# A change to a kernel

A Trainium2 kernel in raw Bass. Each change is traced through the code before it is run; then its result is given, and at the end why.

## The inputs

From the reference program:

~~~python
D_MODEL = 1024
BATCH = 1
SEQ = 512
DEPTH = 1
D_MIX = D_MODEL
D_HGRN = D_MIX // 2
HGRN_HEAD_DIM = 128
HGRN_HEADS = D_HGRN // HGRN_HEAD_DIM
HGRN_CHUNK = 64
D_ATTN = D_MIX - D_HGRN
ATTN_HEAD_DIM = 64
ATTN_HEADS = D_ATTN // ATTN_HEAD_DIM
DILATED_PATTERNS = ((128, 1), (512, 4), (2048, 16))
D_IN_PROJ = 4 * D_HGRN + 3 * D_ATTN
N_EXPERTS = 32
TOP_K = 4
D_EXPERT = D_MODEL
SWIGLU_ALPHA = 1.702
SWIGLU_LIMIT = 7.0
MOE_BLOCK = 128
NORM_EPS = 1e-6
kernel_name = 'hymba_hgrn2_dilated_moe_block'
_drawn_inputs = setup_inputs
def setup_inputs(seed: int = 0) -> dict:
    key = jax.random.key(seed)
    ks = jax.random.split(key, 16)
    f32 = jnp.float32
    nrm = lambda k, shape, scale: jax.random.normal(k, shape, f32) * scale
    return {
        'x': jax.random.normal(ks[0], (BATCH, SEQ, D_MODEL), f32),
        'norm1_g': 1.0 + nrm(ks[1], (DEPTH, D_MODEL), 0.02),
        'w_in': nrm(ks[2], (DEPTH, D_MODEL, D_IN_PROJ), D_MODEL ** -0.5),
        'hgrn_lb_logits': nrm(ks[3], (DEPTH + 1, D_HGRN), 0.5),
        'hgrn_norm_g': 1.0 + nrm(ks[4], (DEPTH, D_HGRN), 0.02),
        'attn_norm_g': 1.0 + nrm(ks[5], (DEPTH, D_ATTN), 0.02),
        'w_out': nrm(ks[6], (DEPTH, D_MIX, D_MODEL), D_MIX ** -0.5),
        'norm2_g': 1.0 + nrm(ks[7], (DEPTH, D_MODEL), 0.02),
        'router_w': nrm(ks[8], (DEPTH, D_MODEL, N_EXPERTS), D_MODEL ** -0.5),
        'router_b': nrm(ks[9], (DEPTH, N_EXPERTS), 0.01),
        'w_up': nrm(ks[10], (DEPTH, N_EXPERTS, D_MODEL, 2 * D_EXPERT), D_MODEL ** -0.5),
        'b_up': nrm(ks[11], (DEPTH, N_EXPERTS, 2 * D_EXPERT), 0.01),
        'w_down': nrm(ks[12], (DEPTH, N_EXPERTS, D_EXPERT, D_MODEL), D_EXPERT ** -0.5),
        'b_down': nrm(ks[13], (DEPTH, N_EXPERTS, D_MODEL), 0.01),
        'final_norm_g': 1.0 + nrm(ks[14], (D_MODEL,), 0.02),
    }
def setup_inputs(seed=0):
    import zlib
    import numpy as np
    out = dict(_drawn_inputs(seed))
    spreads = {}
    factors = {'hgrn_norm_g': 3.163, 'b_up': 8.0, 'b_down': 8.0, 'final_norm_g': 2.872}
    for name, (base, spread) in spreads.items():
        noise = np.random.default_rng([zlib.crc32(name.encode()), seed]).standard_normal(out[name].shape)
        drawn = base * np.exp(spread * noise) if base else spread * noise
        out[name] = __import__('jax').numpy.asarray(drawn.astype(out[name].dtype))
    for name, factor in factors.items():
        out[name] = (out[name] * factor).astype(out[name].dtype)
    return out
~~~

## The kernel

This version passes the check below. Parts that the changes do not touch are left out, as marked.

~~~python
import math
from contextlib import ExitStack
import numpy as np
import concourse.bass as bass
from concourse import mybir
F32 = mybir.dt.float32
F32R = mybir.dt.float32r
I32 = mybir.dt.int32
ALU = mybir.AluOpType
ACT = mybir.ActivationFunctionType
AX = mybir.AxisListType
P = 128
SEQ = 512
TT = SEQ // P
D = 1024
DK = D // P
HALF = D // 2
HH = 4
AH = 8
DH = HALF // AH
CH = 32
NCH = SEQ // CH
NE = 32
TOPK = 4
NF = 2 * D
EPS = 1e-6
ALPHA = 1.702
LIMIT = 7.0
SILU_LIMIT = ALPHA * LIMIT / (1.0 + math.exp(-ALPHA * LIMIT))
PATTERNS = ((128, 1), (512, 4), (2048, 16))
MAXX = 16
NEG = -1e30
RAW = 12
SPL = 6
UPC = DK
DNC = DK // 2
NC = UPC + DNC
PH = P // 2
PAIRS = (NE - 4) // 2
SMALLS = (NE - 2) // 2
# ... lines 41 to 51 left out
        count = np.zeros((P, P))
# ... lines 53 to 69 left out
def hybrid_moe_block(nc, x, norm1_g, w_in, lb_logits, hgrn_g, attn_g, w_out, norm2_g, router_w,
# ... lines 71 to 73 left out
    w_up, b_up, w_down, b_down = w_up[0], b_up[0], w_down[0], b_down[0]
    out = out[0]
    normed_dram = nc.dram_tensor("normed_rows", (SEQ + P, D), F32, kind="Internal").ap()
    acc_dram = nc.dram_tensor("residual_rows", (SEQ + P, D), F32, kind="Internal").ap()
    ctx = ExitStack()
    with ctx:
        sems = {}
        def S(name):
            if name not in sems:
                sems[name] = ctx.enter_context(nc.semaphore(name))
            return sems[name]
        top = [16512]
        def at(name, shape, dt=F32):
            size = int(np.prod(shape[1:])) * 4
            t = nc.alloc_sbuf_tensor_at(name, shape, dt, offset=top[0])
            top[0] += -(-size // 32) * 32
            return t
        CW = max(b for _, b in where.values())
        C = at("shape_consts", [P, CW])
        def cst(name):
            a, b = where[name]
            return C[:, a:b]
        ident, ones = cst("ident"), cst("ones")
# ... lines 97 to 104 left out
        CNT = at("counts_i", [P, 2 * MAXX + 8], I32)
        rb_row = at("rb_row", [1, NE])
        shared = top[0]
        def over(name, shape, offset, dt=F32):
            return nc.alloc_sbuf_tensor_at(name, shape, dt, offset=offset)
        X = at("x_rows", [P, TT, D])
        ht0 = top[0]
        HT = at("h_T", [P, DK, SEQ])
        wb0 = top[0]
        Wb = at("w_buf", [P, 2, DK, 512])
        fk0 = top[0]
        F = at("f_T", [P, HH, SEQ])
        K = at("k_T", [P, HH, SEQ])
        Q = at("q_T", [P, HH, SEQ])
        g0 = top[0]
        G = at("gate_T", [P, HH, SEQ])
        v0 = top[0]
        V = at("v_rows", [P, TT, HALF])
        AQ = at("aq_T", [P, 4, SEQ])
        AK = at("ak_T", [P, 4, SEQ])
        AV = at("av_rows", [P, TT, HALF])
        oa0 = top[0]
        OA = at("attn_rows", [P, TT, HALF])
        rw_sb = at("router_w_sb", [P, DK, NE])
        hg0 = top[0]
        QE = at("q_mid", [P, 2, SEQ])
        KE = at("k_mid", [P, 2, SEQ])
        QB = at("q_start", [P, 2, SEQ])
        KD = at("k_end", [P, 2, SEQ])
        B = at("log_decay", [P, SEQ])
        DD = at("decay_to_mid", [P, SEQ])
        DE = at("decay_to_end", [P, SEQ])
        KDT = at("k_end_rows", [P, 2, TT, P])
        A = at("intra_T", [P, 2, TT, P])
        ST = at("states", [P, NCH, P])
        R = at("o_norm", [P, SEQ])
        RM = at("o_mean", [P, SEQ])
        RN = at("o_newton", [P, SEQ])
        SQ = at("o_sq", [P, SEQ])
        vec_rows = at("vec_rows", [24, P])
        HX = over("h_high", [P, DK, SEQ], ht0, F32R)
        HL = over("h_low", [P, DK, SEQ], shared, F32R)
        WPH = over("w_in_high", [P, 4, DK, P], wb0, F32R)
        WPL = over("w_in_low", [P, 4, DK, P], wb0 + 16384, F32R)
        WPR = over("w_in_raw", [P, 2, DK, P], oa0)
        XN = over("x_scaled", [P, TT, D], fk0)
        junk = over("x_sq", [P, D], g0)
        ZR = over("zero_rows", [P, D], hg0)
        E = over("scores", [P, 2, 1280], fk0)
        PTs = over("probs_T", [P, 2, 1280], fk0 + 10240)
        osq = over("attn_sq", [P, TT, DH], fk0 + 20480)
        assert fk0 + 20480 + 1024 <= g0
        H2T = HT[:, 0:HH, :].rearrange("p k s -> p (k s)").rearrange("p (b k m) -> p b k m", b=2, m=P)
        H2 = over("h2_rows", [P, TT, D], v0)
        G2 = over("g2_rows", [P, D], v0 + 16384)
        bias_raw = over("bias_raw", [64, NF + D], v0 + 20480)
        LG = over("router_work", [P, 8, TT * NE], oa0)
        assert v0 + 20480 + 12288 <= oa0 and oa0 + 8192 <= hg0
        top[0] = hg0
        end = top[0] + 46 * 1024 + 512
        assert end <= nc.sbuf_usable_end, (end, nc.sbuf_usable_end)
        slot_at = [(hg0 if n < 6 else fk0 - 6 * 8192 if n < 9 else fk0 - RAW * 8192) + n * 8192 for n in range(RAW)]
        raw = [over(f"w_raw{n}", [P, NF], slot_at[n]) for n in range(RAW)]
        wl = [over(f"w_low{n}", [P, NF], slot_at[n], F32R) for n in range(RAW)]
        assert fk0 + 3 * 8192 <= g0
        wh = over("w_high", [P, SPL, NF], g0, F32R)
        assert g0 + SPL * 8192 <= hg0
        top[0] = shared
        XG = at("gathered", [P, D])
        xh = at("x_high", [P, DK, P], F32R)
        xl = at("x_low", [P, DK, P], F32R)
        gl0 = top[0]
        GL = at("glu", [P, D])
        LN = at("lin", [P, D])
        SG = at("sig", [P, D])
# ... lines 180 to 183 left out
        Y = at("y_rows", [P, D])
        BSU = at("bias_sel_up", [64, P], F32R)
        BSD = at("bias_sel_down", [64, P], F32R)
        BSU2 = at("bias_sel_up_half", [64, P], F32R)
        BSD2 = at("bias_sel_down_half", [64, P], F32R)
        ID = at("expert_ids", [P, NE + 1], I32)
        ES = at("bias_row_at", [64, NE + 1])
        small_row = at("small_row", [P, NE])
        IDXG = at("gather_rows", [P, 1], I32)
        IDXS = at("scatter_rows", [P, 1], I32)
        assert top[0] <= fk0 - 3 * 8192
        SEL = over("slot_sel", [P, TT, P], y0)
        FU = over("up_fold", [P, NF], gl0 + 4096, F32R)
        FY = over("down_fold", [P, D], y0, F32R)
        FM = over("fold", [P, P], fm0, F32R)
# ... lines 199 to 201 left out
        TA = over("turn_sel", [P, TOPK, TT, P], gl0 + 4096)
        TB = over("turn_vals", [P, TOPK, TT, NE, 2], gl0)
        TW = over("turn_work", [P, TOPK, TT, NE], al0)
        TP = over("turn_pos_work", [P, TOPK, TT, NE], al0 + 2048)
        XF = over("final_rows", [P, TT, D], shared)
        GF = over("final_g_rows", [P, D], shared + 16384)
        YF = over("final_out", [P, TT, D], shared + 16384 + 4096)
        PS = ctx.enter_context(nc.psum_tensor("psum", [P, 8, 512], F32))
# ... lines 210 to 232 left out
        BETWEEN = ("g", "aq", "ak", "av")
        for h in range(HH):
            g = BETWEEN[h]
            kv = [("kv", h, j) for j in range(4)]
            jobs += [("kdT", h), ("sc", h)] + ([(g, 0)] + kv if g != "av" else kv + [(g, 0)])
            jobs += [(g, 1), ("o", h), (g, 2), ("ss", h), (g, 3)]
        jobs += [("qk", 0, i) for i in range(TT)]
        for h in range(AH):
            if h + 1 < AH:
                jobs += [("qk", h + 1, i) for i in range(TT)]
            jobs += [("xa", n) for n in ([h - 1] if 1 <= h < AH - 1 else [])]
            jobs += [("pt", h, c) for c in range(3)] + [("pv", h)]
        LATE_SHARES = (2 * TT - 2, 2 * TT - 1)
# ... lines 246 to 256 left out
        def bank(*name):
            return PS[:, number[name] % 8, :]
        def full(eng, *name):
            n = number[name]
            eng.wait_ge(bank_full[n % 8], n // 8 + 1)
        def freed(eng, *name):
            n = number[name]
            eng.wait_ge(bank_free[n % 8], n // 8 + 1)
        def free_sem(*name):
            return bank_free[number[name] % 8]
        def full_sem(*name):
            return bank_full[number[name] % 8]
        GROUPS = {"f": 1, "g": 3, "q": 0, "v": 2, "aq": 4, "ak": 5, "av": 6}
        GORDER = ["f", "q", "v", "g", "aq", "ak", "av"]
        def used(eng, c):
            g = GORDER[c // 4]
            full(eng, g, 3 if g in ("v", "av") else c % 4)
        KB = {0: 0, 1: 512, 3: 896, 2: 1024}
        EOFF = [128 * i * (i + 1) // 2 for i in range(TT)]
        U = PS[:, 0:4, :]
        Yp = PS[:, 4:6, :]
        T = PS[:, 6:8, :].rearrange("p b (k m) -> p (b k) m", m=P)
        Tflat = PS[:, 6:8, :].rearrange("p b f -> p (b f)")
        Uflat = PS[:, 0:4, :].rearrange("p b (f two) -> p (b f) two", two=2)
        Yflat = PS[:, 4:6, :].rearrange("p b f -> p (b f)")
        raw_landed = [S(f"raw_landed{s}") for s in range(RAW)]
        wh_ready, wl_ready, chunk_used = S("wh_ready"), S("wl_ready"), S("chunk_used")
        t_full, t_free = S("t_full"), S("t_free")
        sel_ready, idxg_ready, idxs_ready = S("sel_ready"), S("idxg_ready"), S("idxs_ready")
        slot_ready, turns_ready = S("slot_ready"), S("turns_ready")
        gathered, acc_added, blocks_added = S("gathered"), S("acc_added"), S("blocks_added")
        xh_ready, ah_ready, bsu_ready, bsd_ready = S("xh_ready"), S("ah_ready"), S("bsu_ready"), S("bsd_ready")
        u_free, lin_ready, lin_clipped, a_ready = S("u_free"), S("lin_ready"), S("lin_clipped"), S("a_ready")
        y_ready, y_full = S("y_ready"), S("y_full")
        u_half, u_folded, y_half = S("u_half"), S("u_folded"), S("y_half")
        order_ready, ids_ready = S("order_ready"), S("ids_ready")
        class Chunks:
            def __init__(self, reg, mul, off):
                self.reg, self.mul, self.off = reg, mul, off
            def count(self, n, extra=0):
                return self.reg * self.mul + (self.off + n + extra)
            def slot(self, n, ring):
                return (self.off + n) % ring
            def turn(self, n, ring):
                return self.reg * (self.mul // ring) + (self.off + n) // ring
            def starts(self, n):
                return self.off + n if self.mul == 0 else NC + n
        CHUNKS = [("up", c) for c in range(UPC)] + [("down", c) for c in range(DNC)]
        FIRST = Chunks(0, 0, 0)
        SECOND = Chunks(0, 0, UPC)
        END = Chunks(0, 0, UPC + NC * (NE - 1))
        THIRD = Chunks(0, 0, UPC + NC)
        LAST = Chunks(0, 0, UPC + NC * (NE - 2))
        def big_chunks(i):
            return Chunks(i, 2 * NC, UPC + 2 * NC)
        def small_chunks(i):
            return Chunks(i, 2 * NC, UPC + 3 * NC)
        def over_chunks(j):
            return Chunks(j, NC, NC * NE)
        SEL0, SEL1, X0, TURNS, X1 = range(5)
        def use_a(e):
            return e * 2 + 5
        def use_x(e):
            return e * 2 + 2
        OVER = use_x(NE) + 2
        block = ctx.enter_context(nc.Block())
        @block.sync
        def _(sp):
# ... lines 325 to 341 left out
                    sp.wait_ge(S("w_in_low"), c - 1)
                col = GROUPS[GORDER[c // 4]] * 512 + c % 4 * P
                sp.dma_start(WPR[:, c % 2, :, :], w_in[:, col:col + P].rearrange("(k p) n -> p k n", p=P)
                             ).then_inc(S(f"w_in{c % 2}"), 16)
            full(sp, "av", 3)
            for n in range(2):
                sp.dma_start(Wb[:, n, :, :], w_out[:, n * 512:(n + 1) * 512].rearrange("(k p) n -> p k n", p=P)
                             ).then_inc(S(f"w_out{n}"), 16)
            sp.dma_start(X[:, :, :], xv).then_inc(S("x_again"), 16)
            def load(q, n, m, e):
                kind, c = CHUNKS[n]
                if q.starts(m) >= RAW:
                    sp.wait_ge(chunk_used, q.count(m, 1 - RAW))
                if kind == "up":
                    src = w_up[bass.ds(e, 1), c * P:(c + 1) * P, :].rearrange("e p n -> p (e n)")
                    dst = raw[q.slot(m, RAW)][:, :]
                else:
                    src = w_down[bass.ds(e, 1), 2 * c * P:2 * (c + 1) * P, :].rearrange("e (p t) n -> p (e t n)", t=2)
                    dst = raw[q.slot(m, RAW)][:, :]
                sp.dma_start(dst, src).then_inc(raw_landed[q.slot(m, RAW)], 16)
            def step(q, e_up, e_down, first=0):
                for n in range(first, NC):
                    e = e_up if n < UPC else e_down
                    if e is not None:
                        load(q, n, n if e_up is not None else n - UPC, e)
            freed(sp, "o", HH - 1)
            for n in range(6):
                load(FIRST, n, n, 0)
            sp.wait_ge(S("attn_read"), AH)
            sp.dma_start(G2[:, :], norm2_g.to_broadcast([P, D])).then_inc(S("g2_in"), 16)
            sp.dma_start(bias_raw[0:NE, 0:NF], b_up).then_inc(S("bias_in"), 16)
            sp.dma_start(bias_raw[0:NE, NF:NF + D], b_down).then_inc(S("bias_in"), 16)
            sp.dma_start(bias_raw[NE:2 * NE, 0:NF], b_up).then_inc(S("bias_in"), 16)
            sp.dma_start(bias_raw[NE:2 * NE, NF:NF + D], b_down).then_inc(S("bias_in"), 16)
            load(FIRST, 6, 6, 0)
            load(FIRST, 7, 7, 0)
            load(SECOND, 0, 0, 1)
            accv = acc_dram[0:SEQ, :].rearrange("(t p) d -> p t d", p=P)
            norv = normed_dram[0:SEQ, :].rearrange("(t p) d -> p t d", p=P)
            for i in range(TT):
                for n in range(2):
                    freed(sp, "x2", i, n)
                sp.dma_start(accv[:, i, :], X[:, i, :]).then_inc(S("rows_out"), 16)
                sp.wait_ge(S("h2_rows"), i + 1)
                sp.dma_start(norv[:, i, :], H2[:, i, :]).then_inc(S("rows_out"), 16)
            for n in range(1, 4):
                load(SECOND, n, n, 1)
            step(SECOND, 1, 0, first=4)
            def expert_at(n):
                return sp.value_load(ID[0:1, bass.ds(n, 1)], min_val=0, max_val=NE - 1)
            sp.wait_ge(ids_ready, 1)
            e2 = expert_at(2)
            step(THIRD, e2, 1)
            with sp.Fori(0, PAIRS) as i:
                e_before, e_big, e_small = expert_at(i * 2 + 2), expert_at(i * 2 + 3), expert_at(i * 2 + 4)
                step(big_chunks(i), e_big, e_before)
# ... lines 398 to 403 left out
            with sp.Fori(0, MAXX) as j:
                with sp.If(nx > j):
                    ex = sp.value_load(CNT[0:1, bass.ds(j + MAXX, 1)], min_val=0, max_val=NE - 1)
                    step(over_chunks(j), ex, ex)
            sp.wait_ge(blocks_added, nx + (NE + 1))
# ... lines 409 to 417 left out
        def _(pool):
            pool.memset(warm[:, 0:1], 1.0).then_inc(S("warm"), 1)
            pool.memset(ZR[:, :], 0.0).then_inc(S("zero_rows"), 1)
            def gather(g, col, x_before, rows=P):
                if x_before is not None:
                    pool.wait_ge(gathered, g * 16)
                    pool.wait_ge(t_full, x_before + 1)
                pool.sem_inc(S("rows_wanted"), 1)
                pool.tensor_copy(IDXG[:, 0:1], row_t[:, bass.ds(col, 1)]).then_inc(idxg_ready, 1)
                pool.wait_ge(idxg_ready, g + 1)
                pool.sem_inc(S("gathers_begun"), 1)
                pool.indirect_dma_start(XG[0:rows, :], None, normed_dram, bass.IndirectOffsetOnAxis(IDXG[0:rows, 0:1], 0)
                                        ).then_inc(gathered, 16)
            def scatter(q, col, rows=P):
                pool.tensor_copy(IDXS[:, 0:1], row_t[:, bass.ds(col, 1)]).then_inc(idxs_ready, 1)
                pool.wait_ge(y_ready, q + 1)
                pool.wait_ge(idxs_ready, q + 1)
                pool.sem_inc(S("scatters_begun"), 1)
                pool.indirect_dma_start(acc_dram, bass.IndirectOffsetOnAxis(IDXS[0:rows, 0:1], 0), Y[0:rows, :], None,
                                        compute_op=ALU.add).then_inc(acc_added, 16)
                pool.wait_ge(acc_added, (q + 1) * 16)
                pool.sem_inc(blocks_added, 1)
            def expert_at(n):
                return pool.value_load(ID[0:1, bass.ds(n, 1)], min_val=0, max_val=NE)
# ... lines 442 to 470 left out
        def root(act, r, mean):
            act.activation(r, mean, ACT.Sqrt).then_inc(S("root"), 1)
        def hgrn_exps(act, h):
            b = h % 2
            if h >= 2:
                full(act, "o", h - 2)
            if h == 0:
                act.wait_ge(S("zeros_out"), 32)
            act.wait_ge(S("decays"), 3 * h + 3)
            act.activation(QE[:, b, :], DD[:, :], ACT.Exp).then_inc(S("exps"), 1)
            act.activation(KE[:, b, :], DD[:, :], ACT.Exp, scale=-1.0).then_inc(S("exps"), 1)
            act.activation(KD[:, b, :], DE[:, :], ACT.Exp).then_inc(S("exps"), 1)
            act.activation(QB[:, b, :], B[:, :], ACT.Exp).then_inc(S("exps"), 1)
            act.activation(dec[:, NCH * b:NCH * (b + 1)], B[:, CH - 1::CH], ACT.Exp).then_inc(S("exps"), 1)
        @block.scalar
        def _(act):
# ... lines 487 to 498 left out
            def w_high(c):
                act.wait_ge(S(f"w_in{c % 2}"), 16 * (c // 2 + 1))
                if c >= 4:
                    used(act, c - 4)
                act.activation(WPH[:, c % 4, :, :], WPR[:, c % 2, :, :], ACT.Copy).then_inc(S("w_in_high"), 1)
# ... lines 504 to 530 left out
            def projected(h, j):
                g = BETWEEN[h]
                full(act, g, j)
                if g == "g":
                    act.activation(G[:, j, :], bank(g, j), ACT.Sigmoid).then_inc(S("g_sig"), 1)
                else:
                    buf = {"aq": AQ, "ak": AK, "av": AV}[g]
                    act.activation(buf[:, j, :], bank(g, j), ACT.Copy).then_inc(free_sem(g, j), 1)
                if h + 1 < HH:
                    w_high(16 + 4 * h + j)
            def end_rows(h):
                full(act, "kdT", h)
                act.activation(KDT[:, h % 2, :, :], bank("kdT", h).rearrange("p (t m) -> p t m", m=P), ACT.Copy
                               ).then_inc(free_sem("kdT", h), 1)
# ... lines 545 to 558 left out
            for h in range(AH):
# ... lines 560 to 564 left out
                for c in range(3):
# ... lines 566 to 568 left out
                    if h >= 2:
                        full(act, "pv", h - 2)
                    lo, hi = (0, 512) if c == 0 else (1024, 1280)
                    act.activation(PTs[:, h % 2, lo:hi], bank("pt", h, c)[:, 0:hi - lo], ACT.Copy
                                   ).then_inc(free_sem("pt", h, c), 1)
# ... lines 574 to 587 left out
                    full(act, "h2T", i - 1, 1)
                    if i >= 3:
                        full(act, "lg", i - 3)
                    act.activation(H2T[:, (i - 1) % 2, 4:8, :], bank("h2T", i - 1, 1).rearrange("p (k m) -> p k m", m=P),
                                   ACT.Copy).then_inc(free_sem("h2T", i - 1, 1), 1)
            act.wait_ge(S("lg_shifted"), 1)
            act.activation(LG[:, 1, :], LG[:, 1, :], ACT.Exp).then_inc(S("lg_exp"), 1)
            act.activation(warm[:, 2:3], warm[:, 0:1], ACT.Silu).then_inc(S("tables"), 1)
            def cast(q, n, m):
                act.wait_ge(raw_landed[q.slot(m, RAW)], (q.turn(m, RAW) + 1) * 16)
                if q.starts(m) >= SPL:
                    act.wait_ge(chunk_used, q.count(m, 1 - SPL))
                act.activation(wh[:, q.slot(m, SPL), :], raw[q.slot(m, RAW)][:, :], ACT.Copy).then_inc(wh_ready, 1)
            def x_high(use, rows=P):
                act.wait_ge(t_full, use + 1)
                act.activation(xh[:, :, 0:rows], T[:, :, 0:rows], ACT.Copy).then_inc(xh_ready, 1)
            def a_high(use, rows=P):
                act.wait_ge(t_full, use + 1)
                act.activation(ah[:, :, 0:rows], T[:, :, 0:rows], ACT.Copy, scale=1.0 / ALPHA).then_inc(ah_ready, 1)
            def up_low_rows(q, up_chunks_end):
                act.wait_ge(chunk_used, up_chunks_end)
                act.wait_ge(a_ready, q)
                act.activation(FU[PH:P, :], U[PH:P, :, :].rearrange("p b f -> p (b f)"), ACT.Copy).then_inc(u_half, 1)
            def down_low_rows(q, down_chunks_end):
                act.wait_ge(chunk_used, down_chunks_end)
                act.wait_ge(blocks_added, q + 1)
                act.activation(FY[PH:P, :], Yflat[PH:P, :], ACT.Copy).then_inc(y_half, 1)
            def silu(q, up_chunks_end):
                act.wait_ge(chunk_used, up_chunks_end)
                if not isinstance(q, int) or q:
                    act.wait_ge(a_ready, q)
                act.activation(LN[:, :], Uflat[:, :, 1], ACT.Copy, bias=1.0).then_inc(lin_ready, 1)
                act.activation(SG[:, :], Uflat[:, :, 0], ACT.Silu, scale=ALPHA).then_inc(u_free, 1)
            def silu_half(fold):
                act.wait_ge(u_folded, fold + 1)
                act.activation(LN[0:PH, :], Uflat[0:PH, :, 1], ACT.Copy, bias=1.0).then_inc(lin_ready, 1)
                act.activation(SG[0:PH, :], Uflat[0:PH, :, 0], ACT.Silu, scale=ALPHA).then_inc(u_free, 1)
            def gated(q, column, rows=P):
                act.wait_ge(y_full, q + 1)
                act.wait_ge(blocks_added, q + 1)
                act.activation(Y[0:rows, :], Yflat[0:rows, :], ACT.Copy, scale=gate_t[0:rows, bass.ds(column, 1)]).then_inc(y_ready, 1)
            def expert_at(n):
                return act.value_load(ID[0:1, bass.ds(n, 1)], min_val=0, max_val=NE - 1)
            def big_step(p, q, fold=None, y_col=None, first=0):
                for n in range(first, NC):
                    cast(q, n, n)
                    if n == 1 and y_col is not None:
                        gated(p - 2, y_col)
                    if n == 3:
                        a_high(use_a(p - 1), P if fold is None else PH)
                    if n == 10:
                        silu(p, q.count(UPC - 1, 1))
                        x_high(use_x(p + 1), PH)
            def small_step(p, q, fold, y_col, y_half_rows):
# ... lines 642 to 662 left out
            cast(SECOND, 1, 1)
            act.wait_ge(chunk_used, FIRST.count(UPC - 1, 1))
            x_high(X1)
            silu(0, FIRST.count(UPC - 1, 1))
# ... lines 667 to 698 left out
        def _(dve):
            link_count = [0]
            def link(ins):
                link_count[0] += 1
                ins.then_inc(S("dve_link"), 1)
                dve.wait_ge(S("dve_link"), link_count[0])
            def mean_eps(dst, src, n):
                dve.tensor_scalar(dst, src, 1.0 / n, EPS, ALU.mult, ALU.add).then_inc(S("mean_eps"), 1)
            roots = [0]
            def refined(r, mean, tmp):
                roots[0] += 1
                dve.wait_ge(S("root"), roots[0])
                link(dve.reciprocal(r, r))
                link(dve.tensor_tensor(tmp, r, r, ALU.mult))
                link(dve.scalar_tensor_tensor(tmp, tmp, -0.5, mean, ALU.mult, ALU.mult))
                return dve.scalar_tensor_tensor(r, tmp, 1.5, r, ALU.add, ALU.mult)
            def spread(col, n):
                return col.unsqueeze(2).broadcast_to([P, col.shape[1], n])
# ... lines 717 to 725 left out
            def w_low(c):
                dve.wait_ge(S("w_in_high"), c + 1)
                dve.tensor_tensor(WPL[:, c % 4, :, :], WPR[:, c % 2, :, :], WPH[:, c % 4, :, :].bitcast(F32), ALU.subtract
                                  ).then_inc(S("w_in_low"), 1)
# ... lines 730 to 752 left out
            def gate(h):
                dve.wait_ge(S("g_sig"), h + 1)
                dve.scalar_tensor_tensor(G[:, h, :], G[:, h, :], hgc[:, h:h + 1], bank("g", h), ALU.mult, ALU.mult
                                         ).then_inc(free_sem("g", h), 1)
            def chunked(ap):
                return ap.rearrange("p (c s) -> p c s", s=CH)
# ... lines 759 to 771 left out
            def scaled(h):
                b = h % 2
                dve.wait_ge(S("exps"), 5 * h + 5)
                if h == 0:
                    freed(dve, "q", 3)
                for buf, by in ((QE, Q), (KE, K), (KD, K), (QB, Q)):
                    dve.tensor_tensor(buf[:, b, :], buf[:, b, :], by[:, h, :], ALU.mult).then_inc(S("qk_scaled"), 1)
# ... lines 779 to 833 left out
            def masked_max(h):
                for i in range(TT):
                    full(dve, "qk", h, i)
                    n = TT * (h % 2) + i
                    if h >= 2:
                        full(dve, "pt", h - 2, 2)
                    dve.tensor_tensor_reduce(E[:, h % 2, EOFF[i]:EOFF[i] + P * (i + 1)], bank("qk", h, i)[:, 0:P * (i + 1)],
                                             cst("pairs")[:, (TT - 1 - i) * P:], 1.0, -3e38, ALU.add, ALU.max,
                                             mx[:, n:n + 1]).then_inc(free_sem("qk", h, i), 1)
                    freed(dve, "qk", h, i)
                    dve.tensor_scalar(nmx[:, n:n + 1], mx[:, n:n + 1], -DH ** -0.5, None, ALU.mult
                                      ).then_inc(S("neg_max"), 1)
            def add_share(*name):
                i, n = (name[1] // 2, name[1] % 2) if name[0] == "xa" else name[1:]
                full(dve, *name)
                dve.tensor_tensor(X[:, i, n * 512:(n + 1) * 512], X[:, i, n * 512:(n + 1) * 512], bank(*name), ALU.add
                                  ).then_inc(free_sem(*name), 1)
# ... lines 851 to 907 left out
            def lgv(n):
                return LG[:, n, :].rearrange("p (t e) -> p t e", e=NE)
# ... lines 910 to 937 left out
            def order_experts():
# ... lines 939 to 948 left out
                link(dve.tensor_scalar(perm[0:NE, :], cst("iota")[0:NE, 0:NE + 1], place, None, ALU.is_equal))
                dve.tensor_scalar(diag[0:NE, :], ident[0:NE, 0:NE], is_small, None, ALU.mult).then_inc(order_ready, 1)
                link(dve.tensor_scalar(BSU2[:, PH:P], ones[0:64, 0:PH], 0.0, None, ALU.mult))
                link(dve.tensor_scalar(BSD2[:, PH:P], ones[0:64, 0:PH], 0.0, None, ALU.mult))
                link(dve.tensor_copy(FM[PH:P, 0:PH], ident[PH:P, PH:P]))
                link(dve.tensor_copy(FM[PH:P, PH:P], ident[PH:P, 0:PH]))
            def ordered():
                dve.wait_ge(S("order_full"), 1)
                link(dve.memset(ID[:, NE:NE + 1], NE))
                dve.tensor_scalar(ID[:, 0:NE], Yflat[:, 0:NE], float(SEQ), None, ALU.add).then_inc(ids_ready, 1)
                link(dve.tensor_copy(ES[:, :], Yflat[0:64, 64:64 + NE + 1]))
                link(dve.tensor_copy(small_row[:, :], Yflat[:, 128:128 + NE]))
# ... lines 961 to 992 left out
            def make_sel(col, offset=None):
                for i in range(TT):
                    p_col = pos_t[:, i, bass.ds(col, 1)]
                    if offset is None:
                        ins = dve.tensor_scalar(SEL[:, i, :], cst("iota"), p_col, None, ALU.is_equal)
                    else:
                        ins = dve.tensor_scalar(SEL[:, i, :], cst("iota"), p_col, offset, ALU.subtract, ALU.is_equal)
                    ins.then_inc(sel_ready, 1)
            def slot_rows(use, col):
                dve.wait_ge(t_full, use + 1)
                dve.tensor_tensor(row_t[:, bass.ds(col, 1)], Tflat[:, 0:1], cst("dump_row")[:, 0:1], ALU.add
                                  ).then_inc(slot_ready, 1)
                dve.tensor_copy(gate_t[:, bass.ds(col, 1)], Tflat[:, 1:2]).then_inc(t_free, 1)
            def turn_values():
                sel, pos = LG[:, 2, :], LG[:, 7, :]
# ... lines 1008 to 1019 left out
            def turn_sels():
                dve.tensor_tensor(TA.rearrange("p k t m -> p (k t) m"), cst("iota").unsqueeze(1).broadcast_to([P, TOPK * TT, P]),
                                  spread(turn_pos, P), ALU.is_equal).then_inc(S("turn_sels"), 1)
            def turn_rows():
                dve.wait_ge(t_full, TURNS + 1)
                rows = Tflat[:, 0:2 * NE].rearrange("p (e two) -> p e two", two=2)
                dump = cst("dump_row")[:, 0:1]
                dve.tensor_copy(row_t[:, NE:NE + 2], dump.broadcast_to([P, 2]))
                dve.tensor_scalar(row_t[:, 2:NE], rows[:, 2:NE, 0], dump, None, ALU.add).then_inc(turns_ready, 1)
                dve.tensor_copy(gate_t[:, 2:NE], rows[:, 2:NE, 1]).then_inc(t_free, 1)
            def split(q, m):
                dve.wait_ge(wh_ready, q.count(m, 1))
                dve.tensor_tensor(wl[q.slot(m, RAW)][:, :], raw[q.slot(m, RAW)][:, :],
                                  wh[:, q.slot(m, SPL), :].bitcast(F32), ALU.subtract).then_inc(wl_ready, 1)
            def x_low(g):
                dve.wait_ge(xh_ready, g + 1)
                dve.tensor_tensor(xl[:, :, :].rearrange("p k m -> p (k m)"), Tflat,
                                  xh[:, :, :].rearrange("p k m -> p (k m)").bitcast(F32), ALU.subtract).then_inc(t_free, 1)
            def x_low_half(g):
                dve.wait_ge(xh_ready, g + 1)
                dve.tensor_tensor(xh[:, :, PH:P], T[:, :, 0:PH], xh[:, :, 0:PH].bitcast(F32), ALU.subtract).then_inc(t_free, 1)
            def a_low(q):
                dve.wait_ge(ah_ready, q + 1)
                dve.scalar_tensor_tensor(al[:, :, :].rearrange("p k m -> p (k m)"), Tflat, 1.0 / ALPHA,
                                         ah[:, :, :].rearrange("p k m -> p (k m)").bitcast(F32), ALU.mult, ALU.subtract
                                         ).then_inc(t_free, 1)
            def a_low_half(q):
                dve.wait_ge(ah_ready, q + 1)
                dve.scalar_tensor_tensor(ah[:, :, PH:P], T[:, :, 0:PH], 1.0 / ALPHA, ah[:, :, 0:PH].bitcast(F32),
                                         ALU.mult, ALU.subtract).then_inc(t_free, 1)
            def bias_row(buf, row, done, cols=P):
                dve.tensor_scalar(buf[:, 0:cols], ones[0:64, 0:cols], row, None, ALU.mult).then_inc(done, 1)
            def of_expert(e):
                return cst("expert_row")[0:64, bass.ds(e, 1)]
            def of_place(n):
                return ES[:, bass.ds(n, 1)]
            def swiglu(q, rows=P):
                dve.wait_ge(lin_ready, q + 1)
                dve.tensor_scalar(LN[0:rows, :], LN[0:rows, :], LIMIT + 1.0, 1.0 - LIMIT, ALU.min, ALU.max).then_inc(lin_clipped, 1)
                dve.wait_ge(u_free, q + 1)
                dve.wait_ge(lin_clipped, q + 1)
                dve.scalar_tensor_tensor(GL[0:rows, :], SG[0:rows, :], SILU_LIMIT, LN[0:rows, :], ALU.min, ALU.mult).then_inc(a_ready, 1)
            def big_step(p, q, half_before, first=0):
                for n in range(first, NC):
                    split(q, n)
# ... lines 1065 to 1077 left out
            def small_step(p, q):
                for n in range(NC):
                    split(q, n)
                    if n == 3:
                        a_low(p - 1)
                        bias_row(BSD, of_place(p - 1), bsd_ready)
                    if n == 9:
                        bias_row(BSU, of_place(p + 1), bsu_ready)
                    if n == 10:
                        x_low(p + 1)
                    if n == 11:
                        swiglu(p, PH)
# ... lines 1090 to 1148 left out
        def _(pe):
            def begin(*name):
                n = number[name]
                if n >= 8:
                    pe.wait_ge(bank_free[n % 8], n // 8)
                return bank(*name)
            def blocks_of(o):
                return o.rearrange("p (t m) -> p t m", m=P)
            def blocks(*name):
                return blocks_of(begin(*name))
            pe.wait_ge(S("c_in"), 16)
            pe.wait_ge(S("vec_in"), 64)
            pe.transpose(begin("vec")[:, 0:24], vec_rows[:, :], ident[0:24, 0:24]).then_inc(full_sem("vec"), 1)
            for k in range(DK):
                o = blocks("hT", k)
# ... lines 1164 to 1170 left out
            def project(g, j):
                c = 4 * GORDER.index(g) + j
                rows = g in ("v", "av")
                pe.wait_ge(S("w_in_low"), c - j + 4 if rows else c + 1)
                o = begin(g, j)
                for k in range(DK):
# ... lines 1177 to 1238 left out
            def attn_scores(h):
                if h == 0:
                    for j in range(4):
                        freed(pe, "aq", j)
                        freed(pe, "ak", j)
                        freed(pe, "av", j)
                r = slice(DH * (h % 2), DH * (h % 2) + DH)
                for i in range(TT):
                    ins = pe.matmul(begin("qk", h, i)[:, 0:(i + 1) * P], AQ[r, h // 2, i * P:(i + 1) * P],
                                    AK[r, h // 2, 0:(i + 1) * P], start=True, stop=True)
                    ins.then_inc(full_sem("qk", h, i), 1)
            def hgrn_share(n):
                if n == 0:
                    for h in range(HH):
                        freed(pe, "o", h)
                    pe.wait_ge(S("w_out0"), 16)
                    pe.wait_ge(S("w_out1"), 16)
                i = n // 2
                o = begin("xa", n)
                for k in range(HH):
                    ins = pe.matmul(o, G[:, k, i * P:(i + 1) * P], Wb[:, n % 2, k, :], start=(k == 0), stop=(k == HH - 1))
                ins.then_inc(full_sem("xa", n), 1)
# ... lines 1261 to 1329 left out
            def select(n, use, col):
                pe.wait_ge(sel_ready, n * TT + TT)
                pe.wait_ge(t_free, use)
                for i in range(TT):
                    ins = pe.matmul(Tflat[:, 0:2], SEL[:, i, :], vals_t[:, i, bass.ds(col, 1), :].rearrange("p a b -> p (a b)"),
                                    start=(i == 0), stop=(i == TT - 1))
                ins.then_inc(t_full, 1)
            def turns():
                pe.wait_ge(S("turn_sels"), 1)
                pe.wait_ge(t_free, TURNS)
                for i in range(TT):
                    for k in range(TOPK):
                        ins = pe.matmul(Tflat[:, 0:2 * NE], TA[:, k, i, :], TB[:, k, i, :, :].rearrange("p e o -> p (e o)"),
                                        start=(i + k == 0), stop=(i + k == TT + TOPK - 2))
                ins.then_inc(t_full, 1)
            def order():
                pe.wait_ge(order_ready, 1)
                pe.matmul(Yflat[:, 0:NE], cst("tok")[0:NE, 0:1].broadcast_to([NE, P]), perm[0:NE, 0:NE], start=True, stop=True)
                pe.matmul(Yflat[0:64, 64:64 + NE + 1], twice[0:NE, :], perm[0:NE, :], start=True, stop=True)
                pe.matmul(Yflat[:, 128:128 + NE], ones[0:NE, :], diag[0:NE, :], start=True, stop=True).then_inc(S("order_full"), 1)
            def x_transposed(g, use, rows=P):
                pe.wait_ge(gathered, (g + 1) * 16)
                pe.wait_ge(t_free, use)
                if rows < P:
                    pe.sem_inc(S("half_turns"), 1)
                for k in range(DK):
                    ins = pe.transpose(T[:, k, 0:rows], XG[0:rows, k * P:(k + 1) * P], ident[0:rows, 0:rows])
                ins.then_inc(t_full, 1)
            def a_transposed(q, use, rows=P):
                pe.wait_ge(a_ready, q + 1)
                pe.wait_ge(t_free, use)
                if rows < P:
                    pe.sem_inc(S("half_turns"), 1)
                for k in range(DK):
                    at_k = k // 2 * 2 * P + k % 2
                    ins = pe.transpose(T[:, k, 0:rows], GL[0:rows, at_k:at_k + 2 * P - 1:2], ident[0:rows, 0:rows])
                ins.then_inc(t_full, 1)
            def products(o, passes, width, first=False, last=False):
                for n, (x_part, w_part) in enumerate(passes):
                    for j in range(width // 512):
                        ins = pe.matmul(o[:, j, :], x_part, w_part[:, j * 512:(j + 1) * 512], start=(first and n == 0),
                                        stop=(last and n == len(passes) - 1))
                return ins
            def passes(high, low, w_high, w_low):
                return (low, w_high), (high, w_high), (high, w_low)
            def half_passes(both, w_high, w_low):
                return (both, w_high), (both, w_low)
            def up(p, sel=None):
                pe.wait_ge(bsu_ready, p + 1)
                pe.wait_ge(t_free, use_x(p) + 1)
                if not isinstance(p, int) or p:
                    pe.wait_ge(u_free, p)
                for j in range(4):
                    pe.matmul(U[:, j, :], (BSU if sel is None else sel)[:, :], bias_hl[:, j * 512:(j + 1) * 512], start=True, stop=False)
            def up_chunk(q, c):
                pe.wait_ge(wl_ready, q.count(c, 1))
                s = q.slot(c, SPL)
                products(U, passes(xh[:, c, :], xl[:, c, :], wh[:, s, :], wl[q.slot(c, RAW)][:, :]), NF, last=(c == UPC - 1)).then_inc(chunk_used, 1)
            def up_chunk_half(q, c):
                pe.wait_ge(wl_ready, q.count(c, 1))
                s = q.slot(c, SPL)
                products(U, half_passes(xh[:, c, :], wh[:, s, :], wl[q.slot(c, RAW)][:, :]), NF, last=(c == UPC - 1)).then_inc(chunk_used, 1)
            def up_fold(fold):
                pe.wait_ge(u_half, fold + 1)
                for j in range(4):
                    ins = pe.matmul(U[:, j, :], FM[PH:P, :], FU[PH:P, j * 512:(j + 1) * 512], start=False, stop=True, skip_group_check=True)
                ins.then_inc(u_folded, 1)
            def down(p, a_use):
                pe.wait_ge(t_free, a_use + 1)
                if not isinstance(p, int) or p:
                    pe.wait_ge(y_ready, p)
            def down_chunk(q, m, c):
                pe.wait_ge(wl_ready, q.count(m, 1))
                s = q.slot(m, SPL)
                for t in range(2):
                    k, w = 2 * c + t, slice(t * D, (t + 1) * D)
                    ins = products(Yp, passes(ah[:, k, :], al[:, k, :], wh[:, s, w], wl[q.slot(m, RAW)][:, w]), D, first=(k == 0))
                ins.then_inc(chunk_used, 1)
            def down_bias(p):
                pe.wait_ge(bsd_ready, p + 1)
                for j in range(2):
                    ins = pe.matmul(Yp[:, j, :], BSD[:, :], bias_hl[:, NF + j * 512:NF + (j + 1) * 512], start=False, stop=True)
                ins.then_inc(y_full, 1)
            def down_bias_half(p):
                pe.wait_ge(bsd_ready, p + 1)
                for j in range(2):
                    pe.matmul(Yp[:, j, :], BSD2[:, :], bias_hl[:, NF + j * 512:NF + (j + 1) * 512], start=True, stop=False)
            def down_chunk_half(q, m, c):
                pe.wait_ge(wl_ready, q.count(m, 1))
                s = q.slot(m, SPL)
                for t in range(2):
                    k, w = 2 * c + t, slice(t * D, (t + 1) * D)
                    ins = products(Yp, half_passes(ah[:, k, :], wh[:, s, w], wl[q.slot(m, RAW)][:, w]), D, last=(k == DK - 1))
                ins.then_inc(chunk_used, 1)
            def down_fold(fold):
                pe.wait_ge(y_half, fold + 1)
                for j in range(2):
                    ins = pe.matmul(Yp[:, j, :], FM[PH:P, :], FY[PH:P, j * 512:(j + 1) * 512], start=False, stop=True, skip_group_check=True)
                ins.then_inc(y_full, 1)
# ... lines 1429 to 1505 left out
def kernel(**inputs):
# ... lines 1507 to 1514 left out
    args = [nc.dram_tensor(name, a.shape, mybir.dt.from_np(a.dtype), kind="ExternalInput").ap() for name, a in arrays.items()]
    out = nc.dram_tensor("out", (1, SEQ, D), F32, kind="ExternalOutput").ap()
# ... lines 1517 to 1520 left out
~~~

## The check

Each version is built for the chip and then run in the instruction-level simulator with its race detector on. The run must end, and the outputs must be finite and agree with the reference within bounds. A version can fail by a data race, a semaphore race, a deadlock, NaN or inf, wrong values, a read of memory that it has not written, or a refusal by the build. The simulator fills memory that was never written with NaN and refuses most reads of bytes that still belong to an earlier tile.

## Change 1, to the kernel above

~~~diff
--- before.py
+++ after.py
@@ -163,8 +163,10 @@
         top[0] = hg0
         end = top[0] + 46 * 1024 + 512
         assert end <= nc.sbuf_usable_end, (end, nc.sbuf_usable_end)
-        slot_at = [(hg0 if n < 6 else fk0 - 6 * 8192 if n < 9 else fk0 - RAW * 8192) + n * 8192 for n in range(RAW)]
-        raw = [over(f"w_raw{n}", [P, NF], slot_at[n]) for n in range(RAW)]
+        pair_at = [hg0, hg0 + 16384, hg0 + 32768, fk0 + 8192, fk0 - 8192, fk0 - 24576]
+        pair_raw = [over(f"w_raw_pair{n}", [P, 2 * NF], pair_at[n]) for n in range(RAW // 2)]
+        slot_at = [pair_at[n // 2] + n % 2 * 8192 for n in range(RAW)]
+        raw = [pair_raw[n // 2][:, n % 2 * NF:(n % 2 + 1) * NF] for n in range(RAW)]
         wl = [over(f"w_low{n}", [P, NF], slot_at[n], F32R) for n in range(RAW)]
         assert fk0 + 3 * 8192 <= g0
         wh = over("w_high", [P, SPL, NF], g0, F32R)
@@ -279,7 +281,7 @@
         Tflat = PS[:, 6:8, :].rearrange("p b f -> p (b f)")
         Uflat = PS[:, 0:4, :].rearrange("p b (f two) -> p (b f) two", two=2)
         Yflat = PS[:, 4:6, :].rearrange("p b f -> p (b f)")
-        raw_landed = [S(f"raw_landed{s}") for s in range(RAW)]
+        raw_landed = [S(f"raw_landed{s}") for s in range(RAW // 2)]
         wh_ready, wl_ready, chunk_used = S("wh_ready"), S("wl_ready"), S("chunk_used")
         t_full, t_free = S("t_full"), S("t_free")
         sel_ready, idxg_ready, idxs_ready = S("sel_ready"), S("idxg_ready"), S("idxs_ready")
@@ -348,34 +350,31 @@
                 sp.dma_start(Wb[:, n, :, :], w_out[:, n * 512:(n + 1) * 512].rearrange("(k p) n -> p k n", p=P)
                              ).then_inc(S(f"w_out{n}"), 16)
             sp.dma_start(X[:, :, :], xv).then_inc(S("x_again"), 16)
-            def load(q, n, m, e):
+            def load_pair(q, n, m, e):
                 kind, c = CHUNKS[n]
                 if q.starts(m) >= RAW:
-                    sp.wait_ge(chunk_used, q.count(m, 1 - RAW))
+                    sp.wait_ge(chunk_used, q.count(m, 2 - RAW))
                 if kind == "up":
-                    src = w_up[bass.ds(e, 1), c * P:(c + 1) * P, :].rearrange("e p n -> p (e n)")
-                    dst = raw[q.slot(m, RAW)][:, :]
+                    src = w_up[bass.ds(e, 1), c * P:(c + 2) * P, :].rearrange("e (p t) n -> p (e t n)", t=2)
                 else:
-                    src = w_down[bass.ds(e, 1), 2 * c * P:2 * (c + 1) * P, :].rearrange("e (p t) n -> p (e t n)", t=2)
-                    dst = raw[q.slot(m, RAW)][:, :]
-                sp.dma_start(dst, src).then_inc(raw_landed[q.slot(m, RAW)], 16)
+                    src = w_down[bass.ds(e, 1), 2 * c * P:2 * (c + 2) * P, :].rearrange("e (p t) n -> p (e t n)", t=4)
+                pair = q.slot(m, RAW) // 2
+                sp.dma_start(pair_raw[pair][:, :], src).then_inc(raw_landed[pair], 16)
             def step(q, e_up, e_down, first=0):
-                for n in range(first, NC):
+                for n in range(first, NC, 2):
                     e = e_up if n < UPC else e_down
                     if e is not None:
-                        load(q, n, n if e_up is not None else n - UPC, e)
+                        load_pair(q, n, n if e_up is not None else n - UPC, e)
             freed(sp, "o", HH - 1)
-            for n in range(6):
-                load(FIRST, n, n, 0)
+            for n in range(0, 6, 2):
+                load_pair(FIRST, n, n, 0)
             sp.wait_ge(S("attn_read"), AH)
             sp.dma_start(G2[:, :], norm2_g.to_broadcast([P, D])).then_inc(S("g2_in"), 16)
             sp.dma_start(bias_raw[0:NE, 0:NF], b_up).then_inc(S("bias_in"), 16)
             sp.dma_start(bias_raw[0:NE, NF:NF + D], b_down).then_inc(S("bias_in"), 16)
             sp.dma_start(bias_raw[NE:2 * NE, 0:NF], b_up).then_inc(S("bias_in"), 16)
             sp.dma_start(bias_raw[NE:2 * NE, NF:NF + D], b_down).then_inc(S("bias_in"), 16)
-            load(FIRST, 6, 6, 0)
-            load(FIRST, 7, 7, 0)
-            load(SECOND, 0, 0, 1)
+            load_pair(FIRST, 6, 6, 0)
             accv = acc_dram[0:SEQ, :].rearrange("(t p) d -> p t d", p=P)
             norv = normed_dram[0:SEQ, :].rearrange("(t p) d -> p t d", p=P)
             for i in range(TT):
@@ -384,8 +383,8 @@
                 sp.dma_start(accv[:, i, :], X[:, i, :]).then_inc(S("rows_out"), 16)
                 sp.wait_ge(S("h2_rows"), i + 1)
                 sp.dma_start(norv[:, i, :], H2[:, i, :]).then_inc(S("rows_out"), 16)
-            for n in range(1, 4):
-                load(SECOND, n, n, 1)
+            for n in range(0, 4, 2):
+                load_pair(SECOND, n, n, 1)
             step(SECOND, 1, 0, first=4)
             def expert_at(n):
                 return sp.value_load(ID[0:1, bass.ds(n, 1)], min_val=0, max_val=NE - 1)
@@ -594,7 +593,7 @@
             act.activation(LG[:, 1, :], LG[:, 1, :], ACT.Exp).then_inc(S("lg_exp"), 1)
             act.activation(warm[:, 2:3], warm[:, 0:1], ACT.Silu).then_inc(S("tables"), 1)
             def cast(q, n, m):
-                act.wait_ge(raw_landed[q.slot(m, RAW)], (q.turn(m, RAW) + 1) * 16)
+                act.wait_ge(raw_landed[q.slot(m, RAW) // 2], (q.turn(m, RAW) + 1) * 16)
                 if q.starts(m) >= SPL:
                     act.wait_ge(chunk_used, q.count(m, 1 - SPL))
                 act.activation(wh[:, q.slot(m, SPL), :], raw[q.slot(m, RAW)][:, :], ACT.Copy).then_inc(wh_ready, 1)
@@ -1353,7 +1352,7 @@
                 if rows < P:
                     pe.sem_inc(S("half_turns"), 1)
                 for k in range(DK):
-                    ins = pe.transpose(T[:, k, 0:rows], XG[0:rows, k * P:(k + 1) * P], ident[0:rows, 0:rows])
+                    ins = pe.transpose(T[:, k, 0:rows], XG[0:rows, k // 2 * 2 * P + k % 2:(k // 2 + 1) * 2 * P:2], ident[0:rows, 0:rows])
                 ins.then_inc(t_full, 1)
             def a_transposed(q, use, rows=P):
                 pe.wait_ge(a_ready, q + 1)
@@ -1361,8 +1360,7 @@
                 if rows < P:
                     pe.sem_inc(S("half_turns"), 1)
                 for k in range(DK):
-                    at_k = k // 2 * 2 * P + k % 2
-                    ins = pe.transpose(T[:, k, 0:rows], GL[0:rows, at_k:at_k + 2 * P - 1:2], ident[0:rows, 0:rows])
+                    ins = pe.transpose(T[:, k, 0:rows], GL[0:rows, k // 4 * 4 * P + k % 4:(k // 4 + 1) * 4 * P:4], ident[0:rows, 0:rows])
                 ins.then_inc(t_full, 1)
             def products(o, passes, width, first=False, last=False):
                 for n, (x_part, w_part) in enumerate(passes):
~~~

### Trace

1. The hunks, in order.
- Layout: six `pair_raw` tensors [P, 4096] at `pair_at`; `raw[n]` becomes a half of a pair; `wl[n]` follows the new `slot_at`.
- `raw_landed`: 12 semaphores become 6.
- `load_pair`: one 2 MiB DMA per two chunks, rows interleaved (t=2 up, t=4 down), wait `q.count(m, 2 - RAW)`.
- Early loads: slots 0-5 as three pairs; pair 3 after `attn_read`; `load(SECOND, 0, 0, 1)` is removed there, and pairs 4 and 5 are issued after the row loop.
- `cast` waits on `raw_landed[slot // 2]`.
- `x_transposed` and `a_transposed` read strided columns.

2. Addresses. Old slots: 0-5 at hg0 + n·8192; 6, 7, 8 at fk0, fk0+8192, fk0+16384; 9, 10, 11 at fk0−24576, −16384, −8192. New: pairs 0-2 cover hg0 to hg0+49152, as before. Pair 3 covers fk0+8192 to fk0+24576, pair 4 fk0−8192 to fk0+8192, pair 5 fk0−24576 to fk0−8192. The union is the same, fk0−24576 to fk0+24576. F, K and Q are 8192 bytes each, so g0 = fk0+24576 and pair 3 ends where `wh` starts. `assert top[0] <= fk0 - 3 * 8192` keeps the expert tiles below pair 5. No pair overlaps another and nothing grows.

3. Does pair 3 land on live bytes? It overlays K and Q, and with them the tail of `E` (fk0 to +10240), `PTs` (+10240 to +20480) and `osq` (+20480 to +21504). It is issued behind `sp.wait_ge(S("attn_read"), AH)`. The old code put slot 8 (fk0+16384 to +24576) and slot 7 at the same point behind the same wait, so these bytes meet the same guard. The line that raises `attn_read` is left out.

4. Does pair 4 or 5 land on `Wb` while it is read? `Wb` is 32768 bytes and ends at fk0, so pair 5 and slot 8 lie inside it. `w_out` sits there and the output projection reads it. Both loads come after the loop with `freed(sp, "x2", i, n)` for all i, n, which blocks the Sync queue before it issues them. This is the position at which the old slots 9-11 were loaded onto the same bytes. Slot 9 (fk0 to +8192) overlays `E`, already behind `attn_read`. `X`, which the `rows_out` DMAs still read, lies below `ht0` and is not reached.

5. Can the later arrival of slot 8 hang the row loop? Chunk 8 (SECOND m=0) now lands only after `h2_rows` reaches 4. A cycle needs `cast(SECOND, 0, 0)` or its split ahead of the h2 work on its engine. In the printed Scalar program `cast` is defined after the `h2T` copies and the `lg_exp` activation; `split` is defined after the router lines on Vector. Every expert step therefore follows the h2 work in program order. The loop also needs nothing from slots 8-11. The call sites themselves are partly left out.

6. Pair alignment. `pair = q.slot(m, RAW) // 2` is right only for an even slot. Offsets: FIRST 0, SECOND 8, THIRD 20, big 32, small 44, LAST 8+360 = 368, END 8+372 = 380, over 384; `mul` is 0, 24 or 12. All are even, and `step` gives even m (n even, or n−8). Lines 398-403 are left out, so their `first` arguments are unseen. With UPC = 8 and NC = 12 a pair never straddles up and down: (0,1)...(6,7) are up, (8,9), (10,11) down.

7. Landing counts. SECOND m=0: slot 8, pair 4, turn 0; casts of m=0 and m=1 both wait 16. SECOND m=4: slot 0, turn 1, wait 32, the second DMA on pair 0. big i=1, m=0: index 56, slot 8, turn 2+2 = 4, wait 80; pair 4 was loaded at 8, 20, 32, 44, 56, five times. END m=2: index 382, slot 10, turn 31, wait 512. Both halves of a pair share `(off+n) // 12`, since the even slot is never 11. One increment of 16 per turn matches.

8. Slot reuse. Loading indices g and g+1 overwrites g−12 and g−11. `chunk_used` must reach g−11+1 = g−10 = `count(m, 2 - RAW)`. SECOND m=4: wait 2, chunks 0 and 1 consumed. The increment sits on the last matmul of each chunk, and the Trainium skill, "TensorE: Matmul & The Clock Gate", states that matmuls complete in program order. The matmul waited on `wl_ready`, the split on `wh_ready`, so cast and split of both old chunks are done. The guard `starts(m) >= RAW` skips only g = 0..10, whose slots are fresh. The same chain shows that the previous DMA on the pair has landed and been waited for, so two DMAs never share a `raw_landed` in flight, the case the Trainium skill, "DMA: Bandwidth & Descriptors", warns of.

9. Does the shallower prefetch close a cycle? Chunk g (even) now needs chunk g−11 consumed rather than g−12. `cast` of g already needs `chunk_used >= g−5` (`1 - SPL`), a stronger condition on an engine that precedes every use. The load's wait is met earlier than that. The order of loads on Sync is unchanged apart from step 5, and `ids_ready` still comes after SECOND.

10. Up values. `(p t)`, t=2, over rows cP to (c+2)P: partition p holds row cP+2p in the first 2048 columns (chunk c) and row cP+2p+1 in the second (chunk c+1). `x_transposed`: k=0 reads 0:256:2, k=1 1:256:2, k=6 768:1024:2, k=7 769:1024:2, each 128 columns, stop within 1024. Partition p of `T[:, k]` is feature (k//2)·256 + 2p + k%2, which equals the weight row. `up_chunk` pairs `xh[:, c]` with chunk c, as needed.

11. Down values. c=0 loads rows 0-511, c=2 rows 512-1023. Partition p holds rows base+4p+t in column blocks t = 0..3 of 1024. Chunk c has t=0,1 and chunk c+1 has t=2,3. `down_chunk` uses k = 2c+t: chunk 1, half 0 gives k=2, row 4p+2; chunk 3, half 1 gives k=7, row 512+4p+3. `a_transposed`: k=2 reads 2:512:4, k=7 reads 515:1024:4, 128 columns each, feature (k//4)·512 + 4p + k%4. They agree.

12. Legality. The source runs are contiguous, 16 KiB per partition, a handful of descriptors per engine, far below 65,535; F32 to F32 needs no cast on the Sync queue. The destination steps partitions in dim 0 only. The strided transpose inputs are free-dim steps of 2 and 4 elements inside the row, and the PSUM output is fp32 with unit step. `raw[...][:, :]` slices an access pattern of `pair_raw`, the name that the DMA writes before `cast` and `split` read it.

13. Forecast. No fault follows from the printed lines. The riskiest new access is pair 4, slot 8 landing inside `Wb`; `freed(sp, "x2", i, n)` ahead of it closes it. The residual doubt lies in the left-out `step` calls and any left-out use of `raw` or `load`. The version should pass.

Verdict before the run: it passes the check (chance of passing: 88 in 100).

### Result

The version passed the check. It also gave the right result on a Trainium2 chip.

## Why change 1 passed

A near version read memory that it had not written, or went out of bounds:

~~~text
RuntimeError: Attempt to read data for sbuf tensor w_raw0_108 (id: 65) accessed memory that's potentially conflicting with
  - w_raw_pair0_102 (line 109, 
~~~

From that version to this one:

~~~diff
--- before.py
+++ after.py
@@ -167,5 +167,5 @@
         pair_raw = [over(f"w_raw_pair{n}", [P, 2 * NF], pair_at[n]) for n in range(RAW // 2)]
         slot_at = [pair_at[n // 2] + n % 2 * 8192 for n in range(RAW)]
-        raw = [over(f"w_raw{n}", [P, NF], slot_at[n]) for n in range(RAW)]
+        raw = [pair_raw[n // 2][:, n % 2 * NF:(n % 2 + 1) * NF] for n in range(RAW)]
         wl = [over(f"w_low{n}", [P, NF], slot_at[n], F32R) for n in range(RAW)]
         assert fk0 + 3 * 8192 <= g0
~~~

The weakest place is the tensor name under which the paired weights are written and then read. `load_pair` writes `pair_raw[pair][:, :]`, so the landed bytes belong to `w_raw_pair0` and its five siblings. `cast` and `split` read `raw[q.slot(m, RAW)][:, :]`. The line `raw = [pair_raw[n // 2][:, n % 2 * NF:(n % 2 + 1) * NF] ...]` makes each `raw[n]` a view of that same tensor, so reader and writer share one name.

The near version kept `over(f"w_raw{n}", [P, NF], slot_at[n])`: the same addresses under a second name that no DMA writes. The message names the pair, a read of `w_raw0_108` against `w_raw_pair0_102`. The reader is likely the first `cast` of slot 0, since `split` waits on `wh_ready`. The rule is the simulator's, visible in the message: most reads of bytes last written under another tensor are refused, this one among them. The bytes and waits were the same, so this is likely harmless on a chip (not run).

`wl[n]` aliases these bytes too, but `split` writes it under its own name before a matmul reads it. In the kernel before the change the `over` line was safe because `load` wrote `raw[...]` itself.

The values rest on the strides matching t=2 and t=4, slot reuse on `2 - RAW`.

The trace in hindsight. Step 12 decided it: `raw` slices `pair_raw`, "the name that the DMA writes". Steps 8, 10 and 11 closed reuse and row order; their counts hold.

In step 3, "The old code put slot 8 ... and slot 7 at the same point" is used to cover "the tail of `E`" and more, which is true, since old slots 7 and 8 held exactly the bytes of pair 3; the old code also loaded slot 6 there, whose bytes now move behind the row loop, which step 4 covers. No number is wrong.

Steps 3, 5 and 6 rested on left-out lines: the `attn_read` increment, the call sites, the unseen `step` calls. The pass settles those doubts for this input. The trace did not test `wl` under its separate name.

To carry over. When a DMA's destination moves to a new, larger tensor laid over old addresses, check that every first reader goes through a view of that tensor, and that any remaining alias is written under its own name before it is read.
